# A change to a kernel

A Trainium2 kernel in raw Bass. Each change is traced through the code before it is run; then its result is given, and at the end why.

## The inputs

From the reference program:

~~~python
D_MODEL = 1024
BATCH = 1
SEQ = 2048
DEPTH = 1
DEC_BATCH = 1
DEC_SEQ = 32
PAST_LEN = 1024
CHUNK = 64
MIX_WIDTH = D_MODEL
D_POOL = MIX_WIDTH // 2
POOL_WINDOWS = (2, 4, 8, 16)
POOL_GROUPS = len(POOL_WINDOWS)
POOL_GC = D_POOL // POOL_GROUPS
POOL_HIST = max(POOL_WINDOWS) - 1
D_ATTN = MIX_WIDTH - D_POOL
HEAD_DIM = 64
N_HEADS = D_ATTN // HEAD_DIM
N_KV_HEADS = 2
KV_GROUP = N_HEADS // N_KV_HEADS
N_IDX_HEADS = 8
D_IDX = 32
TOPK_MAX = 256
Q_BLOCK = 128
NUM_BUCKETS = 32
MAX_DISTANCE = 1024
EPS = 1e-6
ATTN_SCALE = HEAD_DIM ** -0.5
INDEX_SCALE = (D_IDX ** -0.5) * (N_IDX_HEADS ** -0.5)
_IN_SIZES = (D_POOL, D_POOL, N_HEADS * HEAD_DIM, N_KV_HEADS * HEAD_DIM, N_KV_HEADS * HEAD_DIM,
             N_IDX_HEADS * D_IDX, D_IDX, N_IDX_HEADS, D_ATTN)
IN_COLS = sum(_IN_SIZES)
_SPLITS = tuple(int(s) for s in np.cumsum(_IN_SIZES)[:-1])
kernel_name = "hybrid_pool_dsa_streaming_step"
_drawn_inputs = setup_inputs
def setup_inputs(seed: int = 0) -> dict:
    key = jax.random.key(seed)
    ks = jax.random.split(key, 16)
    f32 = jnp.float32
    return {
        "x_prompt": jax.random.normal(ks[0], (BATCH, SEQ, D_MODEL), f32),
        "x_sample": jax.random.normal(ks[1], (DEC_BATCH, DEC_SEQ, D_MODEL), f32),
        "cache_k": jax.random.normal(ks[2], (DEPTH, DEC_BATCH, PAST_LEN, N_KV_HEADS, HEAD_DIM), f32),
        "cache_v": jax.random.normal(ks[3], (DEPTH, DEC_BATCH, PAST_LEN, N_KV_HEADS, HEAD_DIM), f32),
        "cache_kidx": jax.random.normal(ks[4], (DEPTH, DEC_BATCH, PAST_LEN, D_IDX), f32),
        "state_pool": jax.random.normal(ks[5], (DEPTH, DEC_BATCH, POOL_HIST, D_POOL), f32),
        "rel_bias": 0.5 * jax.random.normal(ks[6], (NUM_BUCKETS, N_HEADS), f32),
        "g_pre": 1.0 + 0.01 * jax.random.normal(ks[7], (DEPTH, D_MODEL), f32),
        "w_in": jax.random.normal(ks[8], (DEPTH, D_MODEL, IN_COLS), f32) * D_MODEL ** -0.5,
        "w_pool": jax.random.normal(ks[9], (DEPTH, POOL_GROUPS, POOL_GC, POOL_GC), f32) * POOL_GC ** -0.5,
        "pool_scale": 1.0 + 0.01 * jax.random.normal(ks[10], (DEPTH, D_POOL), f32),
        "w_out": jax.random.normal(ks[11], (DEPTH, MIX_WIDTH, D_MODEL), f32) * MIX_WIDTH ** -0.5,
        "g_post": 1.0 + 0.01 * jax.random.normal(ks[12], (DEPTH, D_MODEL), f32),
    }
def setup_inputs(seed=0):
    import zlib
    import numpy as np
    out = dict(_drawn_inputs(seed))
    spreads = {}
    factors = {}
    for name, (base, spread) in spreads.items():
        noise = np.random.default_rng([zlib.crc32(name.encode()), seed]).standard_normal(out[name].shape)
        drawn = base * np.exp(spread * noise) if base else spread * noise
        out[name] = __import__('jax').numpy.asarray(drawn.astype(out[name].dtype))
    for name, factor in factors.items():
        out[name] = (out[name] * factor).astype(out[name].dtype)
    return out
~~~

## The kernel

This version passes the check below. Parts that the changes do not touch are left out, as marked.

~~~python
from contextlib import ExitStack
import numpy as np
import concourse.bass as bass
from concourse import mybir
ALU = mybir.AluOpType
ACT = mybir.ActivationFunctionType
AX = mybir.AxisListType
F32 = mybir.dt.float32
F32R = mybir.dt.float32r
BF16 = mybir.dt.bfloat16
F16 = mybir.dt.float16
I32 = mybir.dt.int32
U32 = mybir.dt.uint32
P = 128
D = 1024
DC = D // P
SEQ, DEC, PAST = 2048, 32, 1024
CHUNK = 64
NPT = SEQ // P
ST = NPT
NT = NPT + 1
TOKENS = NT * P
DPOOL, NG = 512, 4
HIST = 15
UOFF = 16
NH, HD, NKV, GRP = 8, 64, 2, 4
NIH, DI = 8, 32
TOPK = 256
NBUCKETS = 32
# ... lines 30 to 35 left out
FIRST_ORDER = [(kind, g) for g in range(4) for kind in ("GB", "Q", "GA", "U")]
LAST_ORDER = [(kind, g) for g in range(4) for kind in ("U", "GA")] + [(kind, g) for g in range(4) for kind in ("GB", "Q")]
GROUP = DC * P
# ... lines 39 to 46 left out
ALL_ROUNDS = 26
# ... lines 48 to 61 left out
def phase1_steps():
# ... lines 63 to 100 left out
    for b, (t0, nt) in enumerate(BLOCKS):
        last = b == len(BLOCKS) - 1
        ahead = [] if last else list(range(t0 + nt, t0 + nt + min(3, BLOCKS[b + 1][1])))
        todo = [(k, b, g) for k, g in (LAST_ORDER if last else FIRST_ORDER)]
# ... lines 105 to 177 left out
        elif k in ("Q", "U"):
            fa[s] = len(fa)
        elif k in ("GB", "GA"):
            fg[s] = len(fg)
        elif k in ("TR", "PL", "CK", "HIST", "NP"):
# ... lines 183 to 186 left out
def build(nc, A):
    ctx = ExitStack()
    with ctx:
        keep = {}
        def sb(stack, name, shape, dt):
            return stack.enter_context(nc.sbuf_tensor(name, shape, dt))
        def sem(name):
            return ctx.enter_context(nc.semaphore(name))
        def dram(name, shape, dt=F32):
            return nc.dram_tensor(name, shape, dt, kind="Internal").ap()
        q_dram = [dram(f"q_{part}_scratch", (P, NT, GRP, P)) for part in ("high", "low")]
        gb_dram = dram("gb_scratch", (P, GRP, TOKENS))
        ma_dram = dram("ma_scratch", (P, NG, TOKENS))
        s_dram = dram("s_scratch", (NT, P, SEQ))
        m_dram = dram("mask_scratch", (EARLY[-1] + 1, P, SEQ), BF16)
        g_dram = dram("bias_scratch", (NH, P, GLEN))
        k_dram = dram("sample_keys_scratch", (NKV, P, PAST + P))
        identf = sb(ctx, "identf", [P, P], F32)
# ... lines 205 to 210 stand in the diff
        xs = sb(ctx, "xs", [P, 3, D], F32)
        first_q = [nc.alloc_sbuf_tensor_at(f"first_q{i}", [P, NKV, GRP, P], F32R, offset=xs_at + 4 * D * i)
                   for i in range(3)]
        loaded |= {name: ctx.enter_context(nc.semaphore(name)) for name in ("qh_in0", "qh_in1", "ql_in0")}
# ... lines 215 to 223 stand in the diff
    n += 1
    dve.wait_ge(done, n)
    dve.tensor_scalar(y.bitcast(I32), ms.bitcast(I32), -0.5, MAGIC, ALU.mult, ALU.add).then_inc(done, 1)
    n += 1
    for _ in range(3):
        dve.wait_ge(done, n)
        dve.tensor_tensor(tmp, y, ms, ALU.mult).then_inc(done, 1)
        n += 1
        dve.wait_ge(done, n)
        dve.scalar_tensor_tensor(tmp, tmp, -0.5, y, ALU.mult, ALU.mult).then_inc(done, 1)
        n += 1
        dve.wait_ge(done, n)
        dve.scalar_tensor_tensor(y, tmp, 1.5, y, ALU.add, ALU.mult).then_inc(done, 1)
# ... lines 237 to 247 left out
def normalise(dve, done, n, B, scores, units):
    for s, unit in zip(scores, units):
        dve.tensor_scalar(s, s, unit, None, ALU.mult).then_inc(done, 1)
# ... lines 251 to 279 left out
def choose(dve, done, n, B, i, s):
    def link(ins):
        nonlocal n
        ins.then_inc(done, 1)
        n += 1
    half = half_width(ALL_ROUNDS - 1)
# ... lines 286 to 302 left out
def homes(home):
    EB = home[:, 0:6 * GROUP].rearrange("p (h n) -> p h n", h=NH)
    S0 = home[:, 6 * GROUP:8 * GROUP]
    wout = home[:, 8 * GROUP:16 * GROUP].rearrange("p (c n) -> p c n", c=DC)
    vx = home[:, 16 * GROUP:16 * GROUP + NPT * 3 * HD].rearrange("p (j a d) -> p j a d", j=NPT, a=3)
# ... lines 308 to 318 stand in the diff
    fa, fg, fd, fi = number(steps)
    norm_order = {s[1]: i for i, s in enumerate(x for x in steps if x[0] == "N")}
    pool_order = {s[1:]: i for i, s in enumerate(x for x in steps if x[0] == "PL")}
    with ExitStack() as st:
        WT = home[:, 16 * GROUP:16 * GROUP + DC * TMW].rearrange("p (c n) -> p c n", c=DC)
        WG = {part: home[:, i * GROUP:(i + 1) * GROUP].rearrange("p (c n) -> p c n", c=DC)
# ... lines 325 to 354 left out
        rows = sb(st, "rows", [HIST, 2, DPOOL], F32)
# ... lines 356 to 420 left out
        with nc.Block() as block:
            @block.sync
            def _(sp):
                def load_x(i, t):
# ... lines 425 to 427 left out
                    if t == ST:
                        sp.wait_ge(x_zeroed, 1)
                        sp.dma_start(xs[0:DEC, i % 3, :], A["x_sample"][0]).then_inc(x_in[i % 3], 16)
                    else:
                        sp.dma_start(xs[:, i % 3, :], A["x_prompt"][0, t * P:(t + 1) * P, :]).then_inc(x_in[i % 3], 16)
                order = sorted(norm_order, key=norm_order.get)
                load_x(0, order[0])
                sp.dma_start(gpre[:], A["g_pre"]).then_inc(gpre_in, 16)
                sp.dma_start(onehot, A["bucket_onehot"]).then_inc(bias_in, 16)
                sp.dma_start(relb[:], A["rel_bias"]).then_inc(bias_in, 16)
# ... lines 438 to 450 left out
                sp.dma_start(pscale[:], A["pool_scale"]).then_inc(small_in, 16)
                sp.dma_start(wpool[:], A["w_pool"][0].rearrange("g c d -> c g d")).then_inc(small_in, 16)
                sp.dma_start(fix[:], A["pool_fix"]).then_inc(small_in, 16)
# ... lines 454 to 459 left out
                sp.dma_start(rows[:, 0, :], A["state_pool"][0, 0]).then_inc(hist_in, 16)
                sp.dma_start(kc[:], A["cache_kidx"][0, 0].rearrange("(j p) d -> p j d", p=P)).then_inc(kc_in, 16)
# ... lines 462 to 473 left out
                def early_loads(s):
                    if s == ("GB", last_block, 0):
                        sp.wait_ge(fa_full, fa["H", ST, 1] + 1)
                        for i in range(2):
                            sp.wait_ge(qst_out[i], 16 * len(range(i, NG, 2)))
# ... lines 479 to 485 stand in the diff
                        sp.dma_start(EB, bass.AP(g_dram.tensor, P - 1, [[GLEN - 1, P], [P * GLEN, NH], [1, BIAS_W]]))\
                          .then_inc(loaded["eb_in"], 16)
                    elif s == ("GB", last_block, 1):
                        sp.wait_ge(fa_full, fa["TM", ST, 1] + 1)
                        for i in range(2):
                            sp.wait_ge(kq_out[i], 48 * len(range(i, NT, 2)))
                        for kv in range(NKV):
                            sp.dma_start(vx[:, :, 2 * kv, :],
                                         A["new_v_prompt"][0, 0, :, kv].rearrange("(j p) d -> p j d", p=P))\
                              .then_inc(loaded["v_in"], 16)
                    elif s == ("Q", last_block, 1):
# ... lines 497 to 501 left out
                        sp.dma_start(S0[:, 0:n], s_dram[EARLY[-1] + 1, :, 0:n]).then_inc(loaded["S_in0"], 16)
                for s in steps:
# ... lines 504 to 515 left out
                    elif s[0] == "TM":
# ... lines 517 to 525 left out
                        sp.dma_start(A[f"new_kidx_{new}"][0, 0, a:b], kq[0:r, i, 512:544]).then_inc(kq_out[i], 16)
# ... lines 527 to 653 left out
            def _(act):
# ... lines 655 to 669 left out
                for s in steps:
# ... lines 671 to 743 left out
                    elif s[0] == "TR":
                        _, t, part = s
# ... lines 746 to 756 left out
                        at = place_of(t) * P
# ... lines 758 to 786 left out
            def _(pe):
# ... lines 788 to 822 left out
                def aside(*s):
                    if s[0] == "TR":
                        _, t, part = s
                        o = tm_order[t]
                        bank = fd_bank(s)
# ... lines 828 to 838 left out
                    elif s[0] == "CK":
                        bank = fd_bank(s)
# ... lines 841 to 846 left out
                    elif s[0] == "PL":
                        b, g = s[1:]
                        T = width(b)
                        bank = fd_bank(s)
# ... lines 851 to 863 left out
                for s in steps:
                    if s[0] == "H":
# ... lines 866 to 868 left out
                        for half in range(2):
                            bank = fa_bank(("H", t, half))
# ... lines 871 to 875 left out
                    elif s[0] == "TM":
                        t = s[1]
                        tt = place_in_block(t)
                        for part, (a, b) in enumerate(((C_K, C_QI), (C_QI, C_GB))):
                            bank = fa_bank(("TM", t, part))
# ... lines 881 to 884 left out
                    elif s[0] in ("Q", "GA", "U", "GB"):
# ... lines 886 to 889 left out
                        if s[0] in ("GA", "GB"):
# ... lines 891 to 895 left out
                            bank, full = banks[2], fg_full
                        else:
                            bank, full = fa_bank(s), fa_full
                        contract(bank[:, 0:T], lambda c: WG[s[0], g][:, c, :], lambda c: hT[:, c, 0:T],
                                 inside[s]).then_inc(full, 1)
                    elif s[0] == "HIST":
                        bank = fd_bank(s)
# ... lines 903 to 907 left out
                    elif s[0] == "NP":
                        bank = fd_bank(s)
# ... lines 910 to 919 left out
            def _(dve):
# ... lines 921 to 926 left out
                for s in steps:
# ... lines 928 to 992 left out
                    elif s[0] == "HIST":
                        dve.wait_ge(fd_full, fd[s] + 1)
                        dve.wait_ge(u_ready, pool_order[len(BLOCKS) - 3, NG - 1] + 1)
                        at = UOFF + 2 * P
                        dve.tensor_copy(U[:, :, at + 1:at + UOFF], banks[3][:, 0:64].rearrange("p (g r) -> p g r", g=NG)
                                        [:, :, 0:HIST]).then_inc(fd_free, 1)
                    elif s[0] == "NP":
                        dve.wait_ge(fd_full, fd[s] + 1)
                        dve.tensor_copy(rows[:, 1 - s[1], :], banks[3][0:HIST, :]).then_inc(fd_free, 1)
# ... lines 1002 to 1011 left out
                    elif s[0] == "Q":
# ... lines 1013 to 1016 left out
                        dve.scalar_tensor_tensor(qlow[:, 0:T], banks[k % 2][:, 0:T], ATTN_SCALE,
                                                 qst[:, n_q % 2, 0:T], ALU.mult, ALU.subtract).then_inc(fa_free, 1)
# ... lines 1019 to 1033 left out
                    elif s[0] == "I":
# ... lines 1035 to 1043 left out
                        if h == 0:
                            dve.tensor_scalar(row, relu[:, k % 2, 0:b - a], w, None, ALU.mult).then_inc(relu_used, 1)
# ... lines 1046 to 1053 left out
                        dve.tensor_reduce(peak[:, c:c + 1], row, AX.X, ALU.max, apply_absolute_value=True).then_inc(dve_chain, 1)
# ... lines 1055 to 1063 left out
                        dve.tensor_scalar(unit[:, t:t + 1], peak[:, 0:1], 1e-20, None, ALU.max).then_inc(dve_chain, 1)
# ... lines 1065 to 1068 left out
                        bits = unit[:, t:t + 1].bitcast(I32)
                        dve.tensor_scalar(bits, bits, EXPONENT, None, ALU.bitwise_and).then_inc(dve_chain, 1)
                        n += 1
                        dve.wait_ge(dve_chain, n)
                        dve.tensor_scalar(bits, bits, -1.0, INVERSE, ALU.mult, ALU.add).then_inc(dve_chain, 1)
                        n += 1
# ... lines 1075 to 1081 stand in the diff
        return [(a, min(a + 512, n)) for a in range(0, n, 512)]
    def near(t, kt):
        return place_of(t) - kt < BIAS_TILES
    fx, fl, near_count = {}, {}, {}
    n_near = 0
    for t in range(NT):
# ... lines 1088 to 1093 stand in the diff
                n_near += near(t, kt)
                near_count[t, kv, kt] = n_near
    def queries(t):
        return P if t < NPT else DEC
    def jobs(t):
        return [(t, kv, kt) for kv in range(NKV) for kt in range(key_tiles(t))] if 0 <= t < NT else []
    def last_fl(t, kv=NKV - 1):
        return fl[t, kv, key_tiles(t) - 1]
    def last_fx(t):
        return fx[t, NH - 1, len(chunks(t)) - 1]
# ... lines 1104 to 1109 stand in the diff
    def searched(t):
        return FIRST <= t < NT
    def sslot(t):
        return (t - FIRST) % 3
    def in_order(*series):
        placed = []
        for s, (items, first, last) in enumerate(series):
            for i, x in enumerate(items):
                placed.append((first + (last - first) * i / max(len(items), 1), s, i, x))
        return [x for *_, x in sorted(placed, key=lambda e: e[:3])]
    def pe_step(t):
        before = t - 2 if 0 <= t - 2 < NT else None
# ... lines 1122 to 1136 stand in the diff
        pieces = []
        if searched(u):
            pieces = [("N", u)]
            for r in range(ZOOM_AT):
                pieces += [("K", u, r), ("T", u, r)]
        return in_order(([("E", *j) for j in jobs(t)], 0.0, 1.0), (pieces, 0.02, 0.96),
                        ([("Y", t - 2, 0)] if 0 <= t - 2 < NT else [], 0.5, 0.5),
# ... lines 1144 to 1153 stand in the diff
        act_junk = sb(st, "act_junk", [P, SEQ], BF16)
        act_sum, act_side = (sb(st, f"act_search{i}", [P, 1], F32) for i in range(2))
        minus_cand = sb(st, "minus_cand", [P, 2], F32)
        enough = sb(st, "enough", [P, NT], F32)
        junk = sb(st, "max_junk", [P, 2, 512], BF16)
        qh = [first_q[0], first_q[1], sb(st, "qh2", [P, NKV, GRP, P], F32R)]
        ql = [first_q[2], sb(st, "ql1", [P, NKV, GRP, P], F32R)]
# ... lines 1161 to 1175 stand in the diff
        qh_in = [loaded["qh_in0"], loaded["qh_in1"], sem("qh_in2")]
        ql_in = [loaded["ql_in0"], sem("ql_in1")]
        gpost_in = sem("gpost_in")
        vx_set = sem("vx_set")
# ... lines 1180 to 1186 stand in the diff
        y_out = [sem(f"y_out{i}") for i in range(2)]
        dk = sem("dk")
        enough_set = sem("enough_set")
        halved, cand_taken = sem("halved"), sem("cand_taken")
# ... lines 1191 to 1197 stand in the diff
        sums_out, recip_done = sem("sums_out"), sem("recip_done")
        mean_done, yT_done = sem("mean_done"), sem("yT_done")
# ... lines 1200 to 1202 left out
        with nc.Block() as block:
            @block.sync
            def _(sp):
                def load_S(t):
                    if not searched(t):
                        return
                    if t >= FIRST + 3:
                        sp.wait_ge(S_used, t - FIRST - 2)
                    n = key_tiles(t) * P
                    sp.dma_start(S[sslot(t)][:, 0:n], s_dram[t, :, 0:n]).then_inc(S_in[sslot(t)], 16)
                def load_mask(t):
                    if t in EARLY:
                        if t >= 3:
                            sp.wait_ge(fl_full, last_fl(t - 3) + 1)
                        n = key_tiles(t) * P
                        sp.dma_start(mask[:, t % 3, 0:n], m_dram[t, :, 0:n]).then_inc(mask_in[t % 3], 16)
                def load_high(t):
                    if t < NT:
                        if t >= 3:
                            sp.wait_ge(fl_full, last_fl(t - 3) + 1)
                        load_q_tile(sp, qh[t % 3][:].bitcast(F32), q_dram[0], t, qh_in[t % 3])
                def load_low(t):
# ... lines 1225 to 1233 stand in the diff
                for t in range(NT + 3):
                    if t >= 1:
                        load_low(t + 1)
                        load_high(t + 2)
                    if t < NT:
                        if t >= 2:
# ... lines 1240 to 1245 stand in the diff
                    if 0 <= b < NT:
                        if b >= 2:
                            sp.wait_ge(o_full, 2 * (b - 1))
                        sp.dma_start(ma[:, b % 2], ma_dram[:, :, b * P:(b + 1) * P]).then_inc(ma_in[b % 2], 16)
                    if t == 1:
                        load_S(FIRST + 1)
                        load_S(FIRST + 2)
                        load_out_weights(1)
                        sp.dma_start(gpost[:], A["g_post"].broadcast_to([P, D])).then_inc(gpost_in, 16)
                    if t + 4 >= FIRST + 3:
                        load_S(t + 4)
                    if t >= 3:
                        b = t - 3
                        sp.wait_ge(res_done, b + 1)
                        if b < NPT:
                            sp.dma_start(A["y_prompt"][0, b * P:(b + 1) * P, :], osb[:, b % 2, :])\
                              .then_inc(y_out[b % 2], 16)
                        else:
                            sp.dma_start(A["y_sample"][0], osb[0:DEC, b % 2, :]).then_inc(y_out[b % 2], 16)
                    b = t - 2
                    if 0 <= b < NPT:
# ... lines 1267 to 1281 stand in the diff
            @block.gpsimd
            def _(pool):
                def mean(t):
# ... lines 1285 to 1293 left out
                    pool.tensor_tensor(yT[:, t % 2, :, 0:n], means.rearrange("p (j n) -> p j n", j=GRP),
                                       gb[:, t % 2].rearrange("p (j n) -> p j n", j=GRP)[:, :, 0:n], ALU.mult).then_inc(yT_done, 1)
# ... lines 1296 to 1301 left out
                for t in range(TOPK // P):
                    n = key_tiles(t) * P
# ... lines 1304 to 1317 stand in the diff
                            if t - 3 >= 0:
                                residual(t - 3)
                        if i < len(todo) and near(t, todo[i][2]):
                            _, kv, kt = todo[i]
                            k = fl[t, kv, kt]
# ... lines 1323 to 1329 left out
            def _(act):
                def take_sums(t, kv):
# ... lines 1332 to 1334 left out
                    own = slice(kv * HD, (kv + 1) * HD)
                    other = slice((1 - kv) * HD, (2 - kv) * HD)
                    n = GRP * queries(t)
                    act.activation(osum[own, t % 2, 0:n], wide[0][own, kv * 512:kv * 512 + n], ACT.Copy)\
# ... lines 1339 to 1345 stand in the diff
                waiting = []
                for t in range(NT + 2):
                    for kind, *at in act_step(t):
                        if kind == "N":
                            u = at[0]
                            s = S[sslot(u)][:, 0:key_tiles(u) * P]
                            act.wait_ge(S_in[sslot(u)], 16 * ((u - FIRST) // 3 + 1))
                            act.activation(s, s, ACT.Copy, scale=unit[:, u:u + 1]).then_inc(halved, 1)
# ... lines 1354 to 1364 left out
                        elif kind == "T":
                            u, r = at
                            if r == 0 and u >= FIRST + 2:
                                act.wait_ge(cand_taken, u - FIRST - 1)
# ... lines 1369 to 1378 left out
                        elif kind == "Y":
# ... lines 1380 to 1387 left out
                            act.activation(osb[:, b % 2, i * 512:(i + 1) * 512], wide[1][:, 0:512], ACT.Copy).then_inc(o_free, 1)
                        else:
                            _, kv, kt = at
                            k = fl[t, kv, kt]
                            act.wait_ge(fl_full, k + 1)
# ... lines 1393 to 1395 left out
                            act.activation(E[:, k % 4, :, 0:n],
                                           banks[2 + k % 2][:, 0:GRP * n].rearrange("p (j n) -> p j n", j=GRP), ACT.Exp).then_inc(fl_free, 1)
# ... lines 1398 to 1405 left out
            def _(pe):
                def max_logits(t, h, c):
# ... lines 1408 to 1414 stand in the diff
                    kv, j = divmod(h, GRP)
                    a, b = chunks(t)[c]
# ... lines 1417 to 1439 stand in the diff
                        pe.wait_ge(biased, near_count[t, kv, kt])
                    else:
                        pe.wait_ge(fl_free, k + 1)
                    if kt == 0 and t >= 1:
                        pe.wait_ge(sums_out, 4 * (t - 1) + 2 * (kv + 1))
# ... lines 1445 to 1450 stand in the diff
                              stop=(kt == key_tiles(t) - 1)).then_inc(pv_step, 1)
                def output(t, i, c):
# ... lines 1453 to 1466 left out
                for t in range(-1, NT + 2):
                    if t == NT:
                        for j in behind:
                            weighted_values(*j)
# ... lines 1471 to 1476 stand in the diff
                            logits(*at)
                            behind.append(at)
# ... lines 1479 to 1481 left out
            def _(dve):
                n = 0
                def link(ins):
                    nonlocal n
                    ins.then_inc(dk, 1)
                    n += 1
                def continue_search(u):
                    nonlocal n
                    dve.wait_ge(halved, HALVED * (u - FIRST + 1))
                    dve.tensor_scalar(B.cand[:], minus_cand[:, u % 2:u % 2 + 1], -1.0, None, ALU.mult)\
                       .then_inc(cand_taken, 1)
                    dve.wait_ge(cand_taken, u - FIRST + 1)
                def set_mask(u):
                    nonlocal n
                    w = key_tiles(u) * P
                    if u > FIRST:
                        dve.wait_ge(mask_done, u - FIRST)
                    n = choose(dve, dk, n, B, 0, S[sslot(u)][:, 0:w])
                    dve.wait_ge(fl_full, last_fl(u - 3) + 1)
                    dve.tensor_scalar(mask[:, u % 3, 0:w], B.reach[:, 0:w], MASKED, None, ALU.mult)\
                       .then_inc(mask_done, 1)
                    dve.memset(B.room[:], 0.0).then_inc(S_used, 1)
                def maximum(t, h, c):
                    if h == 0 and c == 0:
# ... lines 1506 to 1509 left out
                        else:
                            dve.wait_ge(mask_done, t - FIRST + 1)
                    k = fx[t, h, c]
                    a, b = chunks(t)[c]
                    dve.wait_ge(fx_full, k + 1)
                    if k >= 2:
# ... lines 1516 to 1530 stand in the diff
                    dve.reciprocal(den[:, t % 2, 0:n], den[:, t % 2, 0:n]).then_inc(recip_done, 1)
                def post_norm(t):
                    nonlocal n
                    dve.wait_ge(o_free, 4 * (t + 1))
                    link(dve.tensor_tensor(root[:, 3:4], ss2[:, t, 0:1], ss2[:, t, 1:2], ALU.add))
# ... lines 1536 to 1540 left out
                for t in range(-1, NT + 3):
                    for kind, *at in dve_step(t):
                        if kind == "R":
                            u, r = at
                            if r == ZOOM_AT:
                                continue_search(u)
                            n = halve(dve, dk, n, B, [S[sslot(u)][:, 0:key_tiles(u) * P]], r, r + 1)
# ... lines 1548 to 1554 stand in the diff
                            post_norm(*at)
                        else:
                            set_mask(*at)
INPUTS = ["x_prompt", "x_sample", "cache_k", "cache_v", "cache_kidx", "state_pool", "rel_bias", "g_pre", "w_in",
# ... lines 1559 to 1566 left out
def tables():
    rel = P - 1 - np.arange(GLEN)
    half = NBUCKETS // 2
# ... lines 1570 to 1598 left out
def program(nc, arrays):
    A = {n: nc.dram_tensor(n, a.shape, mybir.dt.from_np(a.dtype), kind="ExternalInput").ap() for n, a in arrays.items()}
    for n, shape in OUTPUTS.items():
        A[n] = nc.dram_tensor(n, shape, F32, kind="ExternalOutput").ap()
# ... lines 1603 to 1611 left out
~~~

## The check

Each version is built for the chip and then run in the instruction-level simulator with its race detector on. The run must end, and the outputs must be finite and agree with the reference within bounds. A version can fail by a data race, a semaphore race, a deadlock, NaN or inf, wrong values, a read of memory that it has not written, or a refusal by the build. The simulator fills memory that was never written with NaN and refuses most reads of bytes that still belong to an earlier tile.

## Change 1, to the kernel above

~~~diff
--- before.py
+++ after.py
@@ -205,6 +205,7 @@
         identb = sb(ctx, "identb", [P, P], BF16)
         onesb = sb(ctx, "onesb", [P, P], BF16)
         k2 = [sb(ctx, f"k2_{kv}", [P, SEQ], F32R) for kv in range(NKV)]
+        home_at = -(-nc.sbuf_base // 32) * 32
         home = sb(ctx, "home", [P, 16 * GROUP + DC * TMW], F32)
         loaded = {name: ctx.enter_context(nc.semaphore(name)) for name in ("eb_in", "v_in", "S_in0")}
         xs_at = nc.sbuf_base
@@ -215,9 +216,9 @@
         unit = sb(ctx, "unit", [P, NT], F32)
         banks = [ctx.enter_context(nc.psum_tensor(f"bank{i}", [P, 512], F32)) for i in range(4)]
         wide = [ctx.enter_context(nc.psum_tensor(f"wide{i}", [P, 1024], F32)) for i in range(2)]
-        phase1(nc, A, sb, sem, identf, identb, onesb, k2, home, loaded, unit, xs, first_q, banks, wide, q_dram, gb_dram,
+        phase1(nc, A, sb, sem, identf, identb, onesb, k2, home_at, home, loaded, unit, xs, first_q, banks, wide, q_dram, gb_dram,
                ma_dram, s_dram, m_dram, g_dram, k_dram)
-        phase2(nc, A, sb, sem, identf, identb, onesb, k2, home, loaded, unit, xs, first_q, banks, wide, q_dram, gb_dram,
+        phase2(nc, A, sb, sem, identf, identb, onesb, k2, home_at, home, loaded, unit, xs, first_q, banks, wide, q_dram, gb_dram,
                ma_dram, s_dram, m_dram, g_dram, k_dram)
 def inverse_root(dve, done, n, ms, y, tmp, ss, scale):
     dve.tensor_scalar(ms, ss, scale, EPS, ALU.mult, ALU.add).then_inc(done, 1)
@@ -308,11 +309,11 @@
     ma = home[:, 16 * GROUP + NPT * 3 * HD:16 * GROUP + NPT * 3 * HD + 2 * NG * P]\
         .rearrange("p (i g n) -> p i g n", i=2, g=NG)
     return EB, S0, wout, vx, ma
-def load_q_tile(sp, out, part, t, came):
+def load_q_tile(sp, out, part, t, came, halves=2):
     both = part[:, t].rearrange("(k d) j n -> d k (j n)", k=NKV)
-    for half in range(2):
+    for half in range(halves):
         sp.dma_start(out[half * HD:(half + 1) * HD].rearrange("p k j n -> p k (j n)"), both).then_inc(came, 16)
-def phase1(nc, A, sb, sem, identf, identb, onesb, k2, home, loaded, unit, xs, first_q, banks, wide, q_dram, gb_dram, ma_dram,
+def phase1(nc, A, sb, sem, identf, identb, onesb, k2, home_at, home, loaded, unit, xs, first_q, banks, wide, q_dram, gb_dram, ma_dram,
            s_dram, m_dram, g_dram, k_dram):
     steps, inside = phase1_steps()
     in_projection = {piece for pieces in inside.values() for piece in pieces}
@@ -479,7 +480,7 @@
                         sp.wait_ge(qlow_out, 16 * NG)
                         load_q_tile(sp, first_q[0][:].bitcast(F32), q_dram[0], 0, loaded["qh_in0"])
                         load_q_tile(sp, first_q[1][:].bitcast(F32), q_dram[0], 1, loaded["qh_in1"])
-                        load_q_tile(sp, first_q[2][:].bitcast(F32), q_dram[1], 0, loaded["ql_in0"])
+                        load_q_tile(sp, first_q[2][:].bitcast(F32), q_dram[1], 0, loaded["ql_in0"], 1)
                         sp.wait_ge(fa_full, fa["U", last_block, 2] + 1)
                         sp.wait_ge(fg_full, fg["GA", last_block, 2] + 1)
                         sp.wait_ge(bias_out, 128)
@@ -1075,7 +1076,7 @@
                         blind, x = (slice(0, CHUNK), b - CHUNK) if t < NPT else (slice(0, P), PAST + DEC)
                         unseen = S[blind, i % 2, x - a:b - a]
                         dve.tensor_scalar(unseen, unseen, 0.0, small[blind, 3:4], ALU.mult, ALU.add).then_inc(s_ready, 1)
-def phase2(nc, A, sb, sem, identf, identb, onesb, k2, home, loaded, unit, xs, first_q, banks, wide, q_dram, gb_dram, ma_dram,
+def phase2(nc, A, sb, sem, identf, identb, onesb, k2, home_at, home, loaded, unit, xs, first_q, banks, wide, q_dram, gb_dram, ma_dram,
            s_dram, m_dram, g_dram, k_dram):
     def chunks(t):
         n = key_tiles(t) * P
@@ -1088,6 +1089,8 @@
         for h in range(NH):
             for c in range(len(chunks(t))):
                 fx[t, h, c] = len(fx)
+        if t < NPT:
+            fx["X", t] = len(fx)
         for kv in range(NKV):
             for kt in range(key_tiles(t)):
                 fl[t, kv, kt] = len(fl)
@@ -1104,6 +1107,8 @@
     max_banks = [banks[0][:], banks[1][:], wide[1][:, 512:1024]]
     def maxima_of(t):
         return [(t, h, c) for h in range(NH) for c in range(len(chunks(t)))] if 0 <= t < NT else []
+    def maxima_from(t):
+        return 0.08 if t < ST else 0.3
     NSK = PAST // P + 1
     FIRST = EARLY[-1] + 1
     HALVED = 1 + 3 * ZOOM_AT
@@ -1122,15 +1127,17 @@
         outs = [("O", before, i, c) for i in range(2) for c in range(DC)]
         outs = outs if before is not None else []
         return in_order(([("A", *j) for j in jobs(t)], 0.0, 1.0),
-                        ([("M", *m) for m in maxima_of(t + 1)], 0.08, 0.78),
+                        ([("M", *m) for m in maxima_of(t + 1)], maxima_from(t + 1), 0.78),
+                        ([("X", t + 1)] if t + 1 < NPT else [], 0.86, 0.86),
                         (outs[:8], 0.04, 0.46), (outs[8:], 0.54, 0.98))
     def dve_step(t):
         u = t + 2
         rounds = [("R", u, r) for r in range(ZOOM_AT, ALL_ROUNDS)] if searched(u) else []
-        return in_order((rounds, 0.0, 0.8), ([("M", *m) for m in maxima_of(t + 1)], 0.08, 0.78),
+        return in_order((rounds, 0.0, 0.86), ([("M", *m) for m in maxima_of(t + 1)], maxima_from(t + 1), 0.78),
                         ([("I", t - 1)] if 0 <= t - 1 < NT else [], 0.2, 0.2),
                         ([("P", t - 3)] if 0 <= t - 3 < NT else [], 0.5, 0.5),
                         ([("S", t + 1)] if 0 <= t + 1 < NT else [], 0.79, 0.79),
+                        ([("X", t + 1)] if t + 1 < NPT else [], 0.87, 0.87),
                         ([("C", u)] if searched(u) else [], 0.9, 0.9))
     def act_step(t):
         u = t + 3
@@ -1144,10 +1151,15 @@
                         ([("Y", t - 2, 1)] if 0 <= t - 2 < NT else [], 1.0, 1.0))
     with ExitStack() as st:
         EB, S0, wout, vx, ma = homes(home)
-        vxs = sb(st, "vxs", [P, NSK, 3, HD], F32)
-        k2s = [sb(st, f"k2s{kv}", [P, NSK * P], F32R) for kv in range(NKV)]
+        k2u_at = -(-nc.sbuf_base // 32) * 32
+        k2u = [sb(st, f"k2u_{kv}", [P, SEQ], F32R) for kv in range(NKV)]
+        k2u_bits = nc.alloc_sbuf_tensor_at("k2u_bits", [P, NKV * SEQ], F32, offset=k2u_at)
         gpost = sb(st, "gpost", [P, D], F32)
+        S1_at = -(-nc.sbuf_base // 32) * 32
         S1 = sb(st, "S2", [P, 2, SEQ], F32)
+        vxs = nc.alloc_sbuf_tensor_at("vxs", [P, NSK, 3, HD], F32, offset=S1_at + 4 * SEQ)
+        k2s = [nc.alloc_sbuf_tensor_at(f"k2s{kv}", [P, NSK * P], F32R, offset=at)
+               for kv, at in enumerate((home_at + 4 * 6 * GROUP, S1_at))]
         S = [S0, S1[:, 0, :], S1[:, 1, :]]
         B = Search(sb, st, 1, SEQ)
         mask = sb(st, "mask", [P, 3, SEQ], BF16)
@@ -1161,15 +1173,17 @@
         gb = sb(st, "gb", [P, 2, 512], F32)
         xr = sb(st, "xr", [P, D], F32)
         E = sb(st, "E", [P, 4, GRP, P], F32)
-        shift = sb(st, "shift", [P, 2, NH, P], BF16)
+        shift = sb(st, "shift", [P, NH, DEC], BF16)
         osum = sb(st, "osum", [P, 2, 512], F32)
         den = sb(st, "den", [P, 2, 512], F32)
         yT = sb(st, "yT", [P, 2, 4, P], F32)
         sq = sb(st, "sq", [P, 512], BF16)
         mxp = sb(st, "mxp", [P, NH, 4], F32)
-        nmax = sb(st, "nmax", [P, NH], F32)
+        nmax_wide = sb(st, "nmax_wide", [P, P], F32)
+        nmax = nmax_wide[:, HD:HD + NH]
         ss2 = sb(st, "ss2", [P, NT, 2], F32)
         root = sb(st, "root", [P, 4], F32)
+        maxima_used = sb(st, "maxima_used", [P, 1], F32)
         osb = sb(st, "osb", [P, 2, D], F32)
         eb_in, v_in = loaded["eb_in"], loaded["v_in"]
         wout_in = sem("wout_in")
@@ -1180,7 +1194,7 @@
         S_in = [loaded["S_in0"], sem("S_in1"), sem("S_in2")]
         S_used = sem("S_used")
         mask_in = [sem(f"mask_in{i}") for i in range(3)]
-        ks_in = sem("ks_in")
+        ks_in, vxs_in = sem("ks_in"), sem("vxs_in")
         gb_in = [sem(f"gb_in{i}") for i in range(2)]
         ma_in = [sem(f"ma_in{i}") for i in range(2)]
         xr_in = sem("xr_in")
@@ -1191,7 +1205,8 @@
         mask_done = sem("mask_done")
         plain_mask = sem("plain_mask")
         fx_full, fx_free = sem("fx_full"), sem("fx_free")
-        shift_done = sem("shift_done")
+        nmax_set, shift_done = sem("nmax_set"), sem("shift_done")
+        k2u_in, k2u_ones = [sem(f"k2u_in{i}") for i in range(2)], sem("k2u_ones")
         fl_full, fl_free = sem("fl_full"), sem("fl_free")
         biased = sem("biased")
         pv_step = sem("pv_step")
@@ -1225,9 +1240,14 @@
                     if t < NT:
                         if t >= 2:
                             sp.wait_ge(fl_full, last_fl(t - 2) + 1)
-                        load_q_tile(sp, ql[t % 2][:].bitcast(F32), q_dram[1], t, ql_in[t % 2])
+                        load_q_tile(sp, ql[t % 2][:].bitcast(F32), q_dram[1], t, ql_in[t % 2], 1 if t < NPT else 2)
+                def copy_high_keys(i, a, b):
+                    for kv in range(NKV):
+                        sp.dma_start(k2u[kv][0:HD, a:b].bitcast(F32), k2[kv][0:HD, a:b].bitcast(F32)).then_inc(k2u_in[i], 16)
+                copy_high_keys(0, 0, 4 * P)
                 load_mask(2)
                 load_high(2)
+                copy_high_keys(1, 4 * P, SEQ)
                 def load_out_weights(i):
                     sp.dma_start(home[:, (8 + 4 * i) * GROUP:(12 + 4 * i) * GROUP],
                                  A["w_out"][:, 4 * i * GROUP:4 * (i + 1) * GROUP]).then_inc(wout_in, 16)
@@ -1240,6 +1260,17 @@
                             sp.wait_ge(yT_done, t - 1)
                         sp.dma_start(gb[:, t % 2].rearrange("p (j n) -> p j n", j=GRP),
                                      gb_dram[:, :, t * P:(t + 1) * P]).then_inc(gb_in[t % 2], 16)
+                    if t == ST - 1:
+                        sp.wait_ge(vx_set, 2)
+                        sp.wait_ge(S_used, NT - FIRST)
+                        for kv in range(NKV):
+                            sp.dma_start(k2s[kv][:].bitcast(F32), k_dram[kv]).then_inc(ks_in, 16)
+                        for kv in range(NKV):
+                            sp.dma_start(vxs[:, 0:PAST // P, 2 * kv, :],
+                                         A["cache_v"][0, 0, :, kv].rearrange("(j p) d -> p j d", p=P))\
+                              .then_inc(vxs_in, 16)
+                            sp.dma_start(vxs[0:DEC, PAST // P, 2 * kv, :], A["new_v_sample"][0, 0, :, kv])\
+                              .then_inc(vxs_in, 16)
                     if t == 0:
                         load_out_weights(0)
                     b = t - 1
@@ -1267,15 +1298,6 @@
                         sp.dma_start(xr[:], A["x_prompt"][0, b * P:(b + 1) * P, :]).then_inc(xr_in, 16)
                     elif b == ST:
                         sp.dma_start(xr[0:DEC], A["x_sample"][0]).then_inc(xr_in, 16)
-                    if t == 4:
-                        sp.wait_ge(vx_set, 2)
-                        for kv in range(NKV):
-                            sp.dma_start(k2s[kv][:].bitcast(F32), k_dram[kv]).then_inc(ks_in, 16)
-                            sp.dma_start(vxs[:, 0:PAST // P, 2 * kv, :],
-                                         A["cache_v"][0, 0, :, kv].rearrange("(j p) d -> p j d", p=P))\
-                              .then_inc(ks_in, 16)
-                            sp.dma_start(vxs[0:DEC, PAST // P, 2 * kv, :], A["new_v_sample"][0, 0, :, kv])\
-                              .then_inc(ks_in, 16)
                     load_mask(t + 3)
                 for i in range(2):
                     sp.wait_ge(y_out[i], 16 * len(range(i, NT, 2)))
@@ -1304,14 +1326,20 @@
                     pool.memset(mask[:, t, 0:n], 0.0).then_inc(plain_mask, 1)
                     pool.wait_ge(plain_mask, 2 * t + 1)
                     pool.memset(mask[0:CHUNK, t, n - CHUNK:n], MASKED).then_inc(plain_mask, 1)
+                pool.memset(nmax_wide[:], 0.0).then_inc(k2u_ones, 1)
+                pool.wait_ge(k2u_ones, 1)
+                pool.memset(k2u_bits[HD:P, :], 1.0).then_inc(k2u_ones, 1)
+                pool.wait_ge(k2u_ones, 2)
                 pool.memset(vx[:, :, 1, :], 2.0).then_inc(vx_set, 1)
                 for t in range(FIRST, NT):
                     pool.memset(enough[:, t:t + 1], key_tiles(t) * P - 2.0 * TOPK + 1.5).then_inc(enough_set, 1)
-                pool.memset(vxs[:], 2.0).then_inc(vx_set, 1)
                 pool.wait_ge(eb_in, 16)
                 for t in range(NT + 3):
                     todo = jobs(t)
                     for i in range(len(todo) + 1):
+                        if t == ST - 2 and i == len(todo) // 2:
+                            pool.wait_ge(S_used, ST - 2 - FIRST + 1)
+                            pool.memset(vxs[:], 2.0).then_inc(vx_set, 1)
                         if i == len(todo) // 3 and 0 <= t - 1 < NT:
                             mean(t - 1)
                         if i == 2 * len(todo) // 3:
@@ -1339,7 +1367,7 @@
                        .then_inc(sums_out, 1)
                     act.activation(den[own, t % 2, 0:n], wide[0][other, kv * 512:kv * 512 + n], ACT.Copy)\
                        .then_inc(sums_out, 1)
-                load_q_tile(act, ql[1][:].bitcast(F32), q_dram[1], 1, ql_in[1])
+                load_q_tile(act, ql[1][:].bitcast(F32), q_dram[1], 1, ql_in[1], 1)
                 def halved_by(t, r, part):
                     return HALVED * (t - FIRST) + 1 + 3 * r + part
                 act.wait_ge(enough_set, NT - FIRST)
@@ -1408,7 +1436,7 @@
                     if h == 0 and c == 0:
                         pe.wait_ge(qh_in[t % 3], 32 * (t // 3 + 1))
                         if t == ST:
-                            pe.wait_ge(ks_in, 96)
+                            pe.wait_ge(ks_in, 32)
                     k = fx[t, h, c]
                     if k >= 3:
                         pe.wait_ge(fx_free, k - 2)
@@ -1417,23 +1445,37 @@
                     keys = k2[kv] if t < NPT else k2s[kv]
                     pe.matmul(max_banks[k % 3][:, 0:b - a], qh[t % 3][:, kv, j, :], keys[:, a:b], start=True, stop=True)\
                       .then_inc(fx_full, 1)
+                def turn_maxima(t):
+                    k = fx["X", t]
+                    pe.wait_ge(nmax_set, t + 1)
+                    pe.wait_ge(fx_free, k - 2)
+                    pe.transpose(max_banks[k % 3][:, 0:P], nmax_wide[:], identf[:]).then_inc(fx_full, 1)
                 def logits(t, kv, kt):
                     k = fl[t, kv, kt]
                     if kv == 0 and kt == 0:
-                        pe.wait_ge(ql_in[t % 2], 32 * (t // 2 + 1))
+                        pe.wait_ge(ql_in[t % 2], 16 * (t // 2 + 1) + 16 * (t == ST))
                         pe.wait_ge(shift_done, t + 1)
+                        if t == 0:
+                            pe.wait_ge(k2u_ones, 2)
+                            pe.wait_ge(k2u_in[0], 16 * NKV)
+                        if t == 4:
+                            pe.wait_ge(k2u_in[1], 16 * NKV)
                     if k >= 2:
                         pe.wait_ge(fl_free, k - 1)
                     n = queries(t)
                     bank = banks[2 + k % 2][:, 0:GRP * n].rearrange("p (j n) -> p j n", j=GRP)
                     keys = (k2[kv] if t < NPT else k2s[kv])[:, kt * P:(kt + 1) * P]
+                    high = (k2u[kv] if t < NPT else k2s[kv])[:, kt * P:(kt + 1) * P]
                     pe.matmul(bank, keys, qh[t % 3][:, kv, :, 0:n], start=True, stop=False)
-                    pe.matmul(bank, keys, ql[t % 2][:, kv, :, 0:n], start=False, stop=False)
-                    pe.matmul(bank, mask[:, t % 3, kt * P:(kt + 1) * P],
-                              identb[:, 0:n].rearrange("p (a n) -> p a n", a=1).broadcast_to([P, GRP, n]),
-                              start=False, stop=False)
-                    pe.matmul(bank, onesb[:], shift[:, t % 2, kv * GRP:(kv + 1) * GRP, 0:n], start=False, stop=True)\
-                      .then_inc(fl_full, 1)
+                    pe.matmul(bank, high, ql[t % 2][:, kv, :, 0:n], start=False, stop=False)
+                    hide = pe.matmul(bank, mask[:, t % 3, kt * P:(kt + 1) * P],
+                                     identb[:, 0:n].rearrange("p (a n) -> p a n", a=1).broadcast_to([P, GRP, n]),
+                                     start=False, stop=t < NPT)
+                    if t < NPT:
+                        hide.then_inc(fl_full, 1)
+                    else:
+                        pe.matmul(bank, onesb[:], shift[:, kv * GRP:(kv + 1) * GRP, 0:n], start=False, stop=True)\
+                          .then_inc(fl_full, 1)
                 def weighted_values(t, kv, kt):
                     k = fl[t, kv, kt]
                     if near(t, kt):
@@ -1445,6 +1487,8 @@
                     if k == 0:
                         pe.wait_ge(v_in, 32)
                         pe.wait_ge(vx_set, 1)
+                    if t == ST and kv == 0 and kt == 0:
+                        pe.wait_ge(vxs_in, 64)
                     values, n = (vx if t < NPT else vxs), queries(t)
                     pe.matmul(wide[0][:, kv * 512:kv * 512 + GRP * n].rearrange("p (j n) -> p j n", j=GRP),
                               values[:, kt, kv:kv + 2, :].rearrange("p a d -> p (a d)"), E[:, k % 4, :, 0:n], start=(kt == 0),
@@ -1471,6 +1515,8 @@
                     for kind, *at in pe_step(t):
                         if kind == "M":
                             max_logits(*at)
+                        elif kind == "X":
+                            turn_maxima(*at)
                         elif kind == "O":
                             output(*at)
                         else:
@@ -1516,15 +1562,31 @@
                         dve.wait_ge(fx_free, k - 1)
                     dve.tensor_tensor_reduce(junk[:, k % 2, 0:b - a], max_banks[k % 3][:, 0:b - a], mask[:, t % 3, a:b],
                                              1.0, LEAST, ALU.add, ALU.max, mxp[:, h, c:c + 1]).then_inc(fx_free, 1)
-                def set_shift(t):
+                def set_maxima(t):
+                    if t == 0:
+                        dve.wait_ge(k2u_ones, 1)
                     dve.wait_ge(fx_free, last_fx(t) + 1)
-                    link(dve.tensor_reduce(nmax[:], mxp[:, :, 0:len(chunks(t))], AX.X, ALU.max, negate=True))
+                    if t < NPT:
+                        dve.tensor_reduce(nmax, mxp[:, :, 0:len(chunks(t))], AX.X, ALU.max, negate=True)\
+                           .then_inc(nmax_set, 1)
+                        return
+                    link(dve.tensor_reduce(nmax, mxp[:, :, 0:len(chunks(t))], AX.X, ALU.max, negate=True))
                     dve.wait_ge(dk, n)
+                    dve.tensor_tensor(shift[:], identb[:, 0:DEC].rearrange("p (a n) -> p a n", a=1).broadcast_to([P, NH, DEC]),
+                                      nmax.rearrange("p (h a) -> p h a", a=1).broadcast_to([P, NH, DEC]), ALU.mult)\
+                       .then_inc(shift_done, 1)
+                def set_shift_rows(t):
+                    k = fx["X", t]
+                    dve.wait_ge(fx_full, k + 1)
                     if t >= 2:
                         dve.wait_ge(fl_full, last_fl(t - 2) + 1)
-                    dve.tensor_tensor(shift[:, t % 2], identb[:].rearrange("p (a n) -> p a n", a=1).broadcast_to([P, NH, P]),
-                                      nmax[:].rearrange("p (h a) -> p h a", a=1).broadcast_to([P, NH, P]), ALU.mult)\
+                    own = slice(HD, P)
+                    rows = max_banks[k % 3][own, 0:P].rearrange("p (a n) -> p a n", a=1).broadcast_to([HD, NH, P])
+                    head = identf[own, HD:HD + NH].rearrange("p (h a) -> p h a", a=1).broadcast_to([HD, NH, P])
+                    dve.tensor_tensor(ql[t % 2][own].rearrange("p k j n -> p (k j) n"), rows, head, ALU.mult)\
                        .then_inc(shift_done, 1)
+                    dve.wait_ge(shift_done, t + 1)
+                    dve.memset(maxima_used[:], 0.0).then_inc(fx_free, 1)
                 def invert_sums(t):
                     dve.wait_ge(sums_out, 4 * (t + 1))
                     n = GRP * queries(t)
@@ -1548,7 +1610,9 @@
                         elif kind == "M":
                             maximum(*at)
                         elif kind == "S":
-                            set_shift(*at)
+                            set_maxima(*at)
+                        elif kind == "X":
+                            set_shift_rows(*at)
                         elif kind == "I":
                             invert_sums(*at)
                         elif kind == "P":
~~~

### Trace

1. Hunks in order.
- `home_at` records the base of `home`. It is passed to both phases.
- `load_q_tile` gains `halves`. The phase 1 `ql_in0` load uses 1.
- `fx["X", t]` is added for t < NPT, so one more slot in the three `max_banks` and one more `fx_full`/`fx_free` count per prompt tile.
- `maxima_from` delays the maxima of the sample tile. `X` is placed in `pe_step` and `dve_step`, and the rounds stretch to 0.86.
- `k2u`, `k2u_bits`, `nmax_wide` and `maxima_used` are new. `vxs` and `k2s` become aliases of `S1` and `home`. `shift` shrinks to `[P, NH, DEC]`.
- New semaphores: `vxs_in`, `nmax_set`, `k2u_in`, `k2u_ones`.
- SP copies the high keys, and loads `k2s`/`vxs` at t == ST-1 instead of t == 4. Pool sets ones and moves the `vxs` memset.
- PE adds `turn_maxima` and logits use `high`. DVE splits `set_shift` in two.

2. Aliased sizes. `home_at + 4 * 6 * GROUP` is `S0`, 2·1024 floats = 8192 B; `k2s[0]` is 1152 floats = 4608 B. `k2s[1]` takes 4608 B of `S1[:, 0]`. `vxs` is 9·3·64·4 = 6912 B in `S1[:, 1]`. All fit. `k2u_bits` is 16384 B over two adjacent 8192 B tensors. Space: +16384 (k2u), −16128 (vxs and k2s), −3584 (shift), about +500 for the small ones, so phase 2 shrinks.

3. Does the algebra hold? Formerly the second product was `keys` by `ql` with low queries in both halves. Now rows 0:64 of `k2u` (the high keys, by the name of `copy_high_keys`; the writer of `k2` is left out) meet low queries. Rows 64:128 are 1.0 and meet shift rows. `set_shift_rows` writes row 64+r, head h, column n as transposed maxima[64+r, n] times `identf[64+r, 64+h]`, nonzero only at r == h. `nmax` sits in columns 64..71 of `nmax_wide`, so the transpose places head h on row 64+h. The sum over rows is exactly `nmax[n, h]`. The lost product, low key by low query, is second order. Rounding of the shift is common to every key and cancels in the normalisation.

4. Is every row of `ql` and `k2u` written before reading? `set_shift_rows` writes all of `own`, 64 rows by 8 heads by 128. The lower rows come from the one-half load. `nmax_wide` is cleared whole by Pool; DVE waits `k2u_ones` 1 at t == 0, and PE reads after `nmax_set`. Logits at t = 0 wait `k2u_ones` 2 and `k2u_in[0]` 32, two copies of 16, covering 512 columns. Tiles 0..3 need key tiles 0..3 if `key_tiles(t)` is t+1 (its body is not printed). At t = 4 `k2u_in[1]` 32 covers the rest. DMA and memset touch disjoint partitions.

5. Query counts. Slot 0 holds tiles 0, 2, .., 16: eight times 16 plus 32 = 160. The wait at t = 16 is 16·9 + 16 = 160. Slot 1 at t = 15 gives 8·16 = 128, and the wait is 128, with tile 1 loaded by ACT using halves 1. The sample tile reads `k2s` on all rows and loads both halves.

6. Could overwriting `ql` race? `load_low(16)` waits `last_fl(14) + 1`; logits of 14 had waited `shift_done`, so the DVE write is ordered too. `set_shift_rows(t)` waits `last_fl(t - 2) + 1`. The `fl_full` increment now sits on `hide`, the last matmul of the group for prompt tiles. The Trainium skill says matmuls complete in program order on TensorE, so the `ql` read has ended.

7. The `fx` ring. Tile 0 has k = 0..7, and X is k = 8 if it has one chunk. X waits `fx_free` 6, freeing item 5, the former user of bank 8 % 3 = 2. The next maxima, k = 9, wait `fx_free` 7. `set_maxima(0)` waits `fx_free` 8 and increments `nmax_set` to 1; X writes its bank; DVE waits `fx_full` 9, reads, waits `shift_done` 1, then the memset raises `fx_free` to 9. k = 11 into bank 2 waits for 9, so the PSUM read is over. A middle tile behaves alike, and the last X is t = 15. DVE order is M up to 0.78, S 0.79, X 0.87; PE issues X at 0.86 after M. Counts match on both sides.

8. The prompt path of `set_maxima` drops the `dk` wait. Can the next write of `mxp` overtake its read? The following maxima come after X in DVE order. X waits `fx_full`, raised by a transpose that waited `nmax_set`, so the reduce is complete. The next write of `nmax` likewise follows the transpose. For t = 16, `link` and `wait_ge(dk, n)` remain before the product.

9. Operand rules. The DVE product has one PSUM input, and all operands start at partition 64, the same quadrant. The transpose is fp32 SBUF into fp32 PSUM. Pool touches only SBUF. `has_written`: later matmuls in that bank use `start=True`, so a transpose leaves nothing harmful.

10. Reuse of the score slots. The SP load waits `S_used` NT−FIRST, all searches done, so both `k2s` writes are safe for any FIRST. The `vxs` memset waits only 15−FIRST, which covers tiles up to 14. It is safe if tile 14 is the last in slot 2, that is FIRST divisible by 3. EARLY is left out. With that residue tile 15 uses `S0` and tile 16 `S1[:, 0]`, matching the layout where only `vxs` is set early. With another residue the memset would race; the printed lines do not decide it.

11. Loads of values: four DMAs give 64 on `vxs_in`, after `vx_set` 2; PE waits 64 at the first sample value job. `ks_in` is now two DMAs, 32, matching the wait. `vx_set` 1 is still the `vx` memset, issued first.

12. Deadlock over the late loads. Pool at t = 14 needs the search of tile 14, at DVE step 12, which depends on no Pool work of step 14. SP at t = 15 needs `C` of tile 16, at the end of DVE step 14. That follows X of 15, which PE issues at 0.86 of step 14. The scores of 16 were requested by SP at t = 12, and the high queries of 15 at t = 13. PE asks for `ks_in` at 0.3 of step 15. DVE at 0.87 waiting for PE at 0.86 is satisfied: PE needs there, among other earlier work, the earlier S, ACT's exponentials and Pool biases, and a Pool residual needs DVE's 0.5. No cycle appears.

13. Weighing. Counts, aliases, quadrants and waits close. The riskiest access is the Pool memset of `vxs` over the third score slot, closed by `pool.wait_ge(S_used, ST - 2 - FIRST + 1)` given FIRST divisible by 3. The next is the write of shift rows, closed by the `fl_full` wait. A pass is expected; a data race in the score slot would be the likeliest miss.

Verdict before the run: it passes the check (chance of passing: 82 in 100).

### Result

The version read memory that it had not written, or went out of bounds.

~~~text
RuntimeError: Attempt to read data for sbuf tensor k2u_0 (id: 60) accessed memory that's potentially conflicting with
  - k2u_bits_7097 (line 1156, 
~~~

## Trying a fix

The simulator refuses a read through `k2u_0` because its bytes conflict with `k2u_bits_7097`, allocated at line 1156; the rest of the message is cut. The change reserves `k2u[0]` and `k2u[1]`, then lays `k2u_bits` over both with `alloc_sbuf_tensor_at`. `pool.memset(k2u_bits[HD:P, :], 1.0)` puts rows 64 to 127 under that second name, while `logits` reads `high` under `k2u_0`. Waits at 2 order the accesses but leave ownership wrong. Step 2 checked only the sizes. A repair must write the ones under each reader's name. `set_maxima(0)` suits this: it already waits for the cleared `nmax_wide`, and DVE can produce F32R ones directly from those zeros, much as it writes `ql`. `k2s`, `vxs` and `first_q` are filled and read under their own names, so they need no like repair.

~~~diff
--- before.py
+++ after.py
@@ -1152,7 +1152,5 @@
     with ExitStack() as st:
         EB, S0, wout, vx, ma = homes(home)
-        k2u_at = -(-nc.sbuf_base // 32) * 32
         k2u = [sb(st, f"k2u_{kv}", [P, SEQ], F32R) for kv in range(NKV)]
-        k2u_bits = nc.alloc_sbuf_tensor_at("k2u_bits", [P, NKV * SEQ], F32, offset=k2u_at)
         gpost = sb(st, "gpost", [P, D], F32)
         S1_at = -(-nc.sbuf_base // 32) * 32
@@ -1328,7 +1326,4 @@
                     pool.memset(mask[0:CHUNK, t, n - CHUNK:n], MASKED).then_inc(plain_mask, 1)
                 pool.memset(nmax_wide[:], 0.0).then_inc(k2u_ones, 1)
-                pool.wait_ge(k2u_ones, 1)
-                pool.memset(k2u_bits[HD:P, :], 1.0).then_inc(k2u_ones, 1)
-                pool.wait_ge(k2u_ones, 2)
                 pool.memset(vx[:, :, 1, :], 2.0).then_inc(vx_set, 1)
                 for t in range(FIRST, NT):
@@ -1457,5 +1452,5 @@
                         pe.wait_ge(shift_done, t + 1)
                         if t == 0:
-                            pe.wait_ge(k2u_ones, 2)
+                            pe.wait_ge(k2u_ones, 1 + NKV)
                             pe.wait_ge(k2u_in[0], 16 * NKV)
                         if t == 4:
@@ -1566,4 +1561,9 @@
                     if t == 0:
                         dve.wait_ge(k2u_ones, 1)
+                        zeros = nmax_wide[HD:P, :].rearrange("p (a n) -> p a n", a=1).broadcast_to([HD, SEQ // P, P])
+                        for kv in range(NKV):
+                            dve.tensor_scalar(k2u[kv][HD:P, :].rearrange("p (a n) -> p a n", n=P), zeros, 0.0, 1.0,
+                                              ALU.mult, ALU.add).then_inc(k2u_ones, 1)
+                        dve.wait_ge(k2u_ones, 1 + NKV)
                     dve.wait_ge(fx_free, last_fx(t) + 1)
                     if t < NPT:
~~~

The overlapping name is gone, and both copies of the high keys now carry DMA rows and DVE ones under the name PE reads. `k2u_ones` counts one Pool increment and two DVE increments, so PE and the later `nmax` write wait for 3. No space is added. The remaining risks are the broadcast view, the F32R output and another fault in the late `k2s` and `vxs` aliases, which this stop may have hidden. A pass is more likely than not. Chance of passing: 77 in 100.

The patched version passed the check.

The run confirms that writing the ones under the `k2u` names satisfies the check; it was not run on a chip. By the code the operand bytes are those of the failing version, so the patch quiets the check rather than curing a wrong byte. `set_maxima(0)` now waits for two DVE writes as well as for the cleared `nmax_wide`. No hunk was tested alone, and the printed lines show no like place to mend.

## Why change 1 failed

The deciding rule is the last sentence of the check: most reads of bytes that still belong to another tensor are refused, however well the accesses are ordered. Before the change there was no `k2u`, and both key products read `k2` or `k2s` directly.

By the code only the checker objects. Two adjacent 8192 B tensors lie under the 16384 B alias, and its memset gave the same rows the same 1.0. A chip was not run.

The trace in hindsight. Step 4 went wrong. It asked whether every row of `k2u` is written before reading and closed on physical coverage and waits. It took for granted that a write through `k2u_bits` counts as a write of `k2u`. Step 2 had stopped at fit, and step 13 repeated the mistake when it said that the aliases close.

The printed code shows the difference. `vxs` and `k2s` also lie over other memory, but each is loaded and read under its own name, and `first_q` is loaded and then read as `qh` and `ql` through the same handles. In the printed lines `k2u_bits` is written and never read, while `k2u` rows 64 to 127 are read and not written under that name.

Step 10's condition on FIRST is no established fault: the patched version keeps those lines and passes. The query counts of step 5 and the `fx` ring of step 7 hold.

To carry over. When a change allocates a second tensor over an existing one, list for each allocated tensor the rows written and the rows read; under this checker, for most reads, a row read through one tensor must have been last written through that same tensor, however well the bytes and waits agree. Slices, rearrangements and bitcasts of one allocation, such as `EB` and `S0` of `home`, count as that tensor.
